# A change to a kernel

A Trainium2 kernel in Tile. Each change is traced through the code before it is run; then its result is given, and at the end why.

## The reference

~~~python
import jax, jax.numpy as jnp
from jax import lax
import numpy as np
D_MODEL = 2048
BATCH = 1
SEQ = 512
DEPTH = 1
HEAD_DIM = 128
N_HEADS_A = D_MODEL // 256
N_KV_A = max(1, N_HEADS_A // 4)
N_HEADS_B = D_MODEL // 256
GRID_W = 64
NA_ROWS = 8
NA_COLS = 16
Q_BLOCK = 128
ROPE_THETA = 10000.0
ROPE_AXIS_DIM = HEAD_DIM // 2
D_FF = -(-(8 * D_MODEL) // (3 * 256)) * 256
NORM_EPS = 1e-6
IN_SPLITS = (
    N_HEADS_A * HEAD_DIM,
    N_KV_A * HEAD_DIM,
    N_KV_A * HEAD_DIM,
    N_HEADS_B * HEAD_DIM,
    N_HEADS_B * HEAD_DIM,
    N_HEADS_B * HEAD_DIM,
    D_MODEL,
    D_MODEL,
)
D_IN = sum(IN_SPLITS)
kernel_name = "hybrid_gqa_natten_gated_encoder_block"
def rms_norm(x, w):
    xf = x.astype(jnp.float32)
    y = xf * lax.rsqrt(jnp.mean(xf * xf, axis=-1, keepdims=True) + NORM_EPS)
    return (y * w.astype(jnp.float32)).astype(x.dtype)
def axial_rope_tables(S):
    t = jnp.arange(S, dtype=jnp.int32)
    row = (t // GRID_W).astype(jnp.float32)
    col = (t % GRID_W).astype(jnp.float32)
    inv = ROPE_THETA ** (-jnp.arange(0, ROPE_AXIS_DIM, 2, dtype=jnp.float32) / ROPE_AXIS_DIM)
    ang = jnp.concatenate([row[:, None] * inv[None], col[:, None] * inv[None]], axis=-1)
    return jnp.cos(ang), jnp.sin(ang)
def apply_rope(x, cos, sin):
    xf = x.astype(jnp.float32).reshape(*x.shape[:-1], HEAD_DIM // 2, 2)
    x0, x1 = xf[..., 0], xf[..., 1]
    c = cos[None, :, None, :]
    s = sin[None, :, None, :]
    out = jnp.stack([x0 * c - x1 * s, x0 * s + x1 * c], axis=-1)
    return out.reshape(x.shape).astype(x.dtype)
def global_gqa(q, k, v):
    B, S, HQ, hd = q.shape
    KVH = k.shape[2]
    G = HQ // KVH
    nb = S // Q_BLOCK
    scale = hd ** -0.5
    qb = q.reshape(B, nb, Q_BLOCK, KVH, G, hd).transpose(1, 0, 2, 3, 4, 5)
    def one_block(qblk):
        s = jnp.einsum('bqkgd,bskd->bkgqs', qblk, k).astype(jnp.float32) * scale
        p = jax.nn.softmax(s, axis=-1).astype(v.dtype)
        return jnp.einsum('bkgqs,bskd->bqkgd', p, v)
    o = lax.map(one_block, qb)
    return o.transpose(1, 0, 2, 3, 4, 5).reshape(B, S, HQ * hd)
def neighbourhood_attention(q, k, v, rpb):
    B, S, H, hd = q.shape
    rows = S // GRID_W
    kr = min(NA_ROWS, rows)
    nk = kr * NA_COLS
    nb = S // Q_BLOCK
    scale = hd ** -0.5
    t = jnp.arange(S, dtype=jnp.int32)
    r = t // GRID_W
    col = t % GRID_W
    rs = jnp.clip(r - kr // 2, 0, rows - kr)
    cs = jnp.clip(col - NA_COLS // 2, 0, GRID_W - NA_COLS)
    key_r = rs[:, None, None] + jnp.arange(kr, dtype=jnp.int32)[None, :, None]
    key_c = cs[:, None, None] + jnp.arange(NA_COLS, dtype=jnp.int32)[None, None, :]
    shape3 = (S, kr, NA_COLS)
    idx = (key_r * GRID_W + key_c).reshape(nb, Q_BLOCK, nk)
    rel_r = jnp.broadcast_to(key_r - r[:, None, None] + (NA_ROWS - 1), shape3).reshape(nb, Q_BLOCK, nk)
    rel_c = jnp.broadcast_to(key_c - col[:, None, None] + (NA_COLS - 1), shape3).reshape(nb, Q_BLOCK, nk)
    qb = q.reshape(B, nb, Q_BLOCK, H, hd).transpose(1, 0, 2, 3, 4)
    def one_block(args):
        qblk, ib, rr, rc = args
        kb = k[:, ib]
        vb = v[:, ib]
        bias = rpb[:, rr, rc].astype(jnp.float32)
        s = jnp.einsum('bqhd,bqnhd->bhqn', qblk, kb).astype(jnp.float32) * scale + bias[None]
        p = jax.nn.softmax(s, axis=-1).astype(v.dtype)
        return jnp.einsum('bhqn,bqnhd->bqhd', p, vb)
    o = lax.map(one_block, (qb, idx, rel_r, rel_c))
    return o.transpose(1, 0, 2, 3, 4).reshape(B, S, H * hd)
def setup_inputs(seed: int = 0) -> dict:
    key = jax.random.key(seed)
    ks = jax.random.split(key, 20)
    f32 = jnp.float32
    D = D_MODEL
    def w(k, shape, fan_in):
        return jax.random.normal(k, shape, f32) * (fan_in ** -0.5)
    def gain(k, shape):
        return 1.0 + 0.05 * jax.random.normal(k, shape, f32)
    return {
        "x": jax.random.normal(ks[0], (BATCH, SEQ, D), f32),
        "c": jax.random.normal(ks[1], (BATCH, D), f32),
        "w_ada": w(ks[2], (DEPTH, D, 6 * D), D) * 0.5,
        "b_ada": 0.02 * jax.random.normal(ks[3], (DEPTH, 6 * D), f32),
        "norm1_w": gain(ks[4], (DEPTH, D)),
        "w_in": w(ks[5], (DEPTH, D, D_IN), D),
        "q_norm_w": gain(ks[6], (DEPTH, HEAD_DIM)),
        "k_norm_w": gain(ks[7], (DEPTH, HEAD_DIM)),
        "nat_rpb": 0.1 * jax.random.normal(ks[8], (DEPTH, N_HEADS_B, 2 * NA_ROWS - 1, 2 * NA_COLS - 1), f32),
        "w_oa": w(ks[9], (DEPTH, N_HEADS_A * HEAD_DIM, D), N_HEADS_A * HEAD_DIM),
        "w_ob": w(ks[10], (DEPTH, N_HEADS_B * HEAD_DIM, D), N_HEADS_B * HEAD_DIM),
        "w_out": w(ks[11], (DEPTH, D, D), D),
        "norm2_w": gain(ks[12], (DEPTH, D)),
        "w_ffn_gate": w(ks[13], (DEPTH, D, D_FF), D),
        "w_ffn_up": w(ks[14], (DEPTH, D, D_FF), D),
        "w_ffn_down": w(ks[15], (DEPTH, D_FF, D), D_FF),
        "final_w": gain(ks[16], (D,)),
    }
def reference(x, c, w_ada, b_ada, norm1_w, w_in, q_norm_w, k_norm_w, nat_rpb,
              w_oa, w_ob, w_out, norm2_w, w_ffn_gate, w_ffn_up, w_ffn_down, final_w):
    B, S, D = x.shape
    cos, sin = axial_rope_tables(S)
    offs = np.cumsum(IN_SPLITS)[:-1].tolist()
    c_act = jax.nn.silu(c)
    for l in range(DEPTH):
        mod = c_act @ w_ada[l] + b_ada[l]
        sh1, sc1, g1, sh2, sc2, g2 = [m[:, None, :] for m in jnp.split(mod, 6, axis=-1)]
        h = rms_norm(x, norm1_w[l]) * (1.0 + sc1) + sh1
        proj = h @ w_in[l]
        qa, ka, va, qb, kb, vb, ga, gb = jnp.split(proj, offs, axis=-1)
        qa = qa.reshape(B, S, N_HEADS_A, HEAD_DIM)
        ka = ka.reshape(B, S, N_KV_A, HEAD_DIM)
        va = va.reshape(B, S, N_KV_A, HEAD_DIM)
        qa = apply_rope(rms_norm(qa, q_norm_w[l]), cos, sin)
        ka = apply_rope(rms_norm(ka, k_norm_w[l]), cos, sin)
        ya = global_gqa(qa, ka, va)
        yb = neighbourhood_attention(
            qb.reshape(B, S, N_HEADS_B, HEAD_DIM),
            kb.reshape(B, S, N_HEADS_B, HEAD_DIM),
            vb.reshape(B, S, N_HEADS_B, HEAD_DIM),
            nat_rpb[l])
        merged = jax.nn.sigmoid(ga) * (ya @ w_oa[l]) + jax.nn.sigmoid(gb) * (yb @ w_ob[l])
        x = x + g1 * (merged @ w_out[l])
        h2 = rms_norm(x, norm2_w[l]) * (1.0 + sc2) + sh2
        ff = (jax.nn.silu(h2 @ w_ffn_gate[l]) * (h2 @ w_ffn_up[l])) @ w_ffn_down[l]
        x = x + g2 * ff
    return rms_norm(x, final_w)
_drawn_inputs = setup_inputs
def setup_inputs(seed=0):
    import zlib
    import numpy as np
    out = dict(_drawn_inputs(seed))
    spreads = {}
    factors = {'b_ada': 3.074,
     'norm1_w': 8.0,
     'q_norm_w': 8.0,
     'k_norm_w': 8.0,
     'nat_rpb': 8.0,
     'norm2_w': 3.782}
    for name, (base, spread) in spreads.items():
        noise = np.random.default_rng([zlib.crc32(name.encode()), seed]).standard_normal(out[name].shape)
        drawn = base * np.exp(spread * noise) if base else spread * noise
        out[name] = __import__('jax').numpy.asarray(drawn.astype(out[name].dtype))
    for name, factor in factors.items():
        out[name] = (out[name] * factor).astype(out[name].dtype)
    return out
~~~

## The kernel

This version passes the check below. Parts that the changes do not touch are left out, as marked.

~~~python
import itertools
from contextlib import ExitStack
import numpy as np
import concourse.bass as bass
import concourse.tile as tile
from concourse import mybir
from concourse._compat import with_exitstack
from concourse.masks import make_identity
F32 = mybir.dt.float32
F32R = mybir.dt.float32r
AF = mybir.ActivationFunctionType
ALU = mybir.AluOpType
AX = mybir.AxisListType
P = 128
D = 2048
T = 512
NT = T // P
KT = D // P
HD = 128
GRID_W = 64
ROWS = T // GRID_W
WIN = 16
HALF = WIN // 2
DFF = 5632
FT = DFF // P
EPS = 1e-6
SCALE = HD ** -0.5
NEG = -1.0e30
QA, KA, VA, QB, KB, VB, GA, GB = 0, 1024, 1280, 1536, 2560, 3584, 4608, 6656
RPB_R, RPB_C = 2 * ROWS - 1, 2 * WIN - 1
TB_PAD = 240
TB_LEN = 945
TB_RUN = 720
def token_order(a):
    n, d = a.shape
    return np.ascontiguousarray(a.reshape(ROWS, GRID_W, d).transpose(1, 0, 2)).reshape(n, d)
def grid_order(a):
    n, d = a.shape
    return np.ascontiguousarray(a.reshape(GRID_W, ROWS, d).transpose(1, 0, 2)).reshape(n, d)
SLICES = [(0, 1), (1, 2)] + [(k, k + 2) for k in range(2, KT, 2)]
# ... lines 41 to 52 left out
def window_masks():
    def block(i, b0, b1):
        m = np.full((P, (b1 - b0) * P), NEG, np.float32)
        for p in range(P):
            col = i * WIN + p // ROWS
            cs = min(max(col - HALF, 0), GRID_W - WIN)
            for kc in range((i + b0) * WIN, (i + b1) * WIN):
                if cs <= kc < cs + WIN:
                    o = (kc - (i + b0) * WIN) * ROWS
                    m[p, o:o + ROWS] = 0.0
        return m
    return np.concatenate([block(1, -1, 2), block(0, 0, 2), block(NT - 1, -1, 1)], axis=1)
@with_exitstack
def encoder_block(ctx: ExitStack, tc, xp, c, w_ada, b_ada, norm1_w, w_in, q_norm_w, k_norm_w, tb,
                  w_oa, w_ob, w_out, norm2_w, w_gate, w_up, w_down, final_w, rope, wmask, out):
    nc = tc.nc
    V, S, G = nc.vector, nc.scalar, nc.gpsimd
    const = ctx.enter_context(tc.tile_pool(name="const", bufs=1))
    small = ctx.enter_context(tc.tile_pool(name="small", bufs=4))
    ps = ctx.enter_context(tc.tile_pool(name="ps", bufs=1, space=bass.MemoryType.PSUM))
    edge = ctx.enter_context(tc.tile_pool(name="edge", bufs=1, side="right"))
    edge.tile([P, 56], F32, name="edge")
    wp = tc.alloc_tile_pool(name="wp", bufs=3, side="right")
    io = tc.alloc_tile_pool(name="io", bufs=3, side="right")
    wbufs = {"raw": 4, "w": 3, "pad": 0, "at": 0}
    def wtile(tag, at=None):
        at = wbufs["at"] if at is None else at
        return wp.tile([P, 1024 + wbufs["pad"]], F32R, tag=tag, name=tag, bufs=wbufs["w"])[:, at:at + 1024]
    dram = ctx.enter_context(tc.tile_pool(name="dram", bufs=1, space=bass.MemoryType.DRAM))
    def bank(tag):
        return ps.tile([P, 512], F32, tag=tag, name=tag, bufs={"mm": 4, "S": 2, "T": 1, "Y": 1}[tag])
    const.tile([P, 32], F32, name="left_edge")
    ident = const.tile([P, P], F32, name="ident")
    make_identity(nc, ident)
    ones = const.tile([P, P], F32, name="ones")
    V.memset(ones, 1.0)
    ones_r = const.tile([P, P], F32R, name="ones_r")
    V.tensor_copy(ones_r, ones)
    def split(hi, lo, src, eng=V):
        S.activation(hi, src, AF.Copy)
        eng.tensor_sub(lo, src, hi)
    def pair(pool, tag, width, bufs):
        return (pool.tile([P, width], F32R, tag=tag + "h", name=tag + "h", bufs=bufs),
                pool.tile([P, width], F32R, tag=tag + "l", name=tag + "l", bufs=bufs))
    def mm3(o, lh, ll, rh, rl, start, stop, **kw):
        nc.tensor.matmul(o, lh, rh, start=start, stop=False, **kw)
        nc.tensor.matmul(o, lh, rl, start=False, stop=False, **kw)
        nc.tensor.matmul(o, ll, rh, start=False, stop=stop, **kw)
    def unit(w, k0, nk, c0, ncol):
        raw = wp.tile([P, 1024], F32, tag="raw", name="raw", bufs=wbufs["raw"])
        r3 = raw[:, :nk * ncol].rearrange("p (k n) -> p k n", k=nk)
        nc.sync.dma_start(r3, w[k0 * P:(k0 + nk) * P, c0:c0 + ncol].rearrange("(k p) n -> p k n", p=P))
        return raw[:, :nk * ncol], r3
    def wsplit(w, k0, nk, c0, ncol, eng=V):
        raw, _ = unit(w, k0, nk, c0, ncol)
        hi, lo = wtile("whi"), wtile("wlo")
        split(hi[:, :nk * ncol], lo[:, :nk * ncol], raw, eng)
        v = lambda t: t[:, :nk * ncol].rearrange("p (k n) -> p k n", k=nk)
        return v(hi), v(lo)
    bg = []
    later = []
    def pump():
        while later:
            later.pop(0)()
        if bg:
            try:
                next(bg[0])
            except StopIteration:
                bg.pop(0)
                pump()
    def form1(ws, c0, g, xs, banks, evac, eng=V):
        nk = 8 // g
        n = len(xs)
        for k0 in range(0, n, nk):
            m = min(nk, n - k0)
            for w, bs in zip(ws, banks):
                hi, lo = wsplit(w, k0, m, c0, g * P, eng)
                for kk in range(m):
                    xh, xl = xs[k0 + kk]
                    for j in range(g):
                        sl = slice(j * P, (j + 1) * P)
                        mm3(bs[j], hi[:, kk, sl], lo[:, kk, sl], xh, xl, k0 + kk == 0, k0 + kk == n - 1)
                pump()
        for wi, bs in enumerate(banks):
            for j in range(g):
                evac(wi, j, bs[j])
    def form2(w, c0, xs, evac, r0=0, eng=V, tiles=range(NT)):
        n = len(xs)
        banks = {i: bank("mm") for i in tiles}
        for k0 in range(0, n, 2):
            m = min(2, n - k0)
            hi, lo = wsplit(w, r0 + k0, m, c0, 512, eng)
            for kk in range(m):
                xh, xl = xs[k0 + kk]
                for i in tiles:
                    sl = slice(i * P, (i + 1) * P)
                    mm3(banks[i], xh[:, sl], xl[:, sl], hi[:, kk], lo[:, kk], k0 + kk == 0, k0 + kk == n - 1)
            pump()
        for i in tiles:
            evac(i, banks[i])
    def rsqrt_mean(ssq, n, width):
        ms = small.tile([P, 24], F32, tag="ms", name="ms")[:, :width]
        r = small.tile([P, 24], F32, tag="rr", name="rr")[:, :width]
        t = small.tile([P, 24], F32, tag="rt", name="rt")[:, :width]
        V.tensor_scalar(ms, ssq, 1.0 / n, EPS, op0=ALU.mult, op1=ALU.add)
        S.activation(t, ms, AF.Sqrt)
        V.reciprocal(r, t)
        V.tensor_mul(t, r, r)
        V.tensor_mul(t, t, ms)
        V.tensor_scalar(t, t, -0.5, 1.5, op0=ALU.mult, op1=ALU.add)
        V.tensor_mul(r, r, t)
        return r
    def square(src, acc):
        junk = io.tile([P, 512], F32, tag="io", name="junk")
        S.activation(junk, src, AF.Square, accum_out=acc)
    def row_rstd(acc):
        ssq = small.tile([P, 1], F32, tag="ssq", name="ssq")
        V.reduce_sum(ssq, acc, axis=AX.X)
        return rsqrt_mean(ssq, D, 1)
    vrow = io.tile([P, 512], F32, tag="io", name="vrow")[:112, :P]
# ... lines 173 to 180 left out
    vec = const.tile([P, 112], F32, name="vec")
    V.tensor_copy(vec, vps[:, :112])
    cact = const.tile([P, KT], F32, name="cact")
# ... lines 184 to 186 left out
    s1 = const.tile([P, KT], F32, name="s1")
    t1 = const.tile([P, KT], F32, name="t1")
    s2 = const.tile([P, KT], F32, name="s2")
    t2 = const.tile([P, KT], F32, name="t2")
    accp = io
    def ada_units(cols, w, pool=None):
        nj = len(cols)
        nk = 1024 // (nj * w)
        for k0 in range(0, KT, nk):
            raw = (pool or wp).tile([P, 1024], F32, tag="raw", name="raw", bufs=5 if pool else wbufs["raw"])
            r4 = raw.rearrange("p (k c n) -> p k c n", k=nk, c=nj)
            for j, col in enumerate(cols):
                src = w_ada[k0 * P:(k0 + nk) * P, col:col + w]
                nc.sync.dma_start(r4[:, :, j], src.rearrange("(k p) n -> p k n", p=P))
            yield [(k0 + e, raw[:, e * nj * w:(e + 1) * nj * w]) for e in range(nk)]
    def ada_acc(cols, w, bias, pool=None):
        acc = accp.tile([P, 512], F32, tag="acc", name="acc", bufs=2)[:, :len(cols) * w]
        if bias:
            G.memset(acc, 0.0)
            nc.sync.dma_start(acc[0:1, :], b_ada[:, cols[0]:cols[0] + w])
        for parts in ada_units(cols, w, pool):
            for k, part in parts:
                if k == 0 and not bias:
                    V.tensor_scalar(acc, part, cact[:, k:k + 1], None, op0=ALU.mult)
                else:
                    V.scalar_tensor_tensor(acc, part, cact[:, k:k + 1], acc, op0=ALU.mult, op1=ALU.add)
            yield None
        yield acc
    def ada_done(y, k0, n, s, b_s, nw, t, b_t):
        sl = slice(k0, k0 + n)
        V.tensor_add(s[:, sl], y[:, :n], b_s[:, sl])
        V.tensor_add(t[:, sl], y[:, n:2 * n], b_t[:, sl])
        V.scalar_tensor_tensor(s[:, sl], s[:, sl], 1.0, nw[:, sl], op0=ALU.add, op1=ALU.mult)
    def ada_mod(sh, sc, k0, n, to, pool=None):
        for acc in ada_acc((sc + k0 * P, sh + k0 * P), n * P, False, pool):
            if acc is None:
                yield
        with tc.high_priority():
            y = bank("Y")
            for j in range(2 * n):
                nc.tensor.matmul(y[:, j:j + 1], acc[:, j * P:(j + 1) * P], ones[:, 0:1], start=True, stop=True)
            ada_done(y, k0, n, *to)
        yield
    def ada_gate(col, q, dst):
        for acc in ada_acc((col + q * 512,), 512, True):
            if acc is None:
                yield
        hi, lo = (io.tile([P, 512], F32R, tag="io", name="ada_s") for _ in range(2))
        split(hi, lo, acc)
        y = bank("Y")
        nc.tensor.matmul(y, ones_r, hi, start=True, stop=False)
        nc.tensor.matmul(y, ones_r, lo, start=False, stop=True)
        o = io.tile([P, 512], F32, tag="io", name="ada_o")
        V.tensor_copy(o[0:1, :], y[0:1, :])
        nc.sync.dma_start(dst[q], o[0:1, :])
        yield
    def rows(dst, src):
        for q in range(4):
            nc.sync.dma_start(dst[:, q * 512:(q + 1) * 512], src[q].partition_broadcast(P).rearrange("p o d -> p (o d)"))
    p_h = tc.alloc_tile_pool(name="p_h", bufs=1, side="left")
    xt = [[p_h.tile([P, 512], F32, tag=f"h{4 * q + i}h", name=f"xt{i}{q}") for q in range(4)]
          for i in range(NT)]
    p_q = tc.alloc_tile_pool(name="p_q", bufs=1, side="left")
    st = lambda dt: p_q.tile([P, 512], dt, tag="st", name="st", bufs=2 * NT)
    q_acc = [st(F32) for _ in range(NT)]
    rp = p_q.tile([P, NT, 2, HD], F32, name="rp")
    p_x = tc.alloc_tile_pool(name="p_x", bufs=1, side="right")
    g_acc = [p_x.tile([P, T], F32, name=f"g_acc{j}") for j in range(12)]
    ssq = p_x.tile([P, 64], F32, name="ssqx")[:, :NT]
    for i in range(NT):
        acc = small.tile([P, 4], F32, tag="acc4", name="acc4")
        bn = small.tile([P, 2, 6], F32, tag="bn", name="bn")
        mv = small.tile([P, 2], F32, tag="mv", name="mv")
# ... lines 260 to 270 left out
    xnT = [p_h.tile([P, T], F32, tag=f"h{k}l", name=f"xnT{k}") for k in range(KT)]
# ... lines 272 to 283 left out
    sg_a = [dram.tile([P, T], F32, name=f"sga{j}") for j in range(KT)]
    sg_b = [dram.tile([P, T], F32, name=f"sgb{j}") for j in range(KT)]
# ... lines 286 to 288 left out
    hT = []
# ... lines 290 to 302 left out
    def features(k0, k1):
        with tc.high_priority():
            for k in range(k0, k1):
                hf = io.tile([P, T], F32, tag="io", name="hf")
                S.activation(hf, xnT[k], AF.Identity, scale=s1[:, k:k + 1], bias=t1[:, k:k + 1])
                hT.append(pair(p_h, f"h{k}", T, 1))
                split(*hT[k], hf)
    A_ENDS, B_ENDS = (0, 1, 2, 4, 8, 12, 16), (0, 2, 6, 10, 14, 16)
    GROUPS = ((QA, q_acc, A_ENDS), (GA, g_acc[:4], A_ENDS), (GA + 512, g_acc[4:8], B_ENDS), (GA + 1024, g_acc[8:], B_ENDS))
# ... lines 312 to 318 left out
        hi, lo = wsplit(w_in, k0, len(ks), KA, 512)
# ... lines 320 to 360 left out
    for j in range(12):
        nc.sync.dma_start(sg_a[j], g_acc[j])
    p_x.release()
    def keep_gate(dst):
        def evac(w, j, b):
            o = io.tile([P, T], F32, tag="go", name="go", bufs=2)
            V.tensor_copy(o, b)
            nc.sync.dma_start(dst[j], o)
        return evac
    def gates(dst, base, j0, j1, eng=V):
        for j in range(j0, j1, 2):
            form1([w_in], base + j * P, 2, hT, [[bank("mm"), bank("mm")]], keep_gate(dst[j:]), eng)
    p_a = tc.alloc_tile_pool(name="p_a", bufs=1, side="right")
    nc.sync.dma_start(rp, rope.rearrange("p (i s d) -> p i s d", i=NT, s=2))
    nw = {}
    for nm, w in (("q", q_norm_w), ("k", k_norm_w)):
        nw[nm] = small.tile([P, HD], F32, tag=f"nw{nm}", name=f"nw{nm}", bufs=1)
        nc.sync.dma_start(nw[nm], w.partition_broadcast(P).rearrange("p o d -> p (o d)"))
    def head_ssq(src, nh, acc):
        for h in range(nh):
            junk = io.tile([P, 512], F32, tag="io", name="junk")[:, :HD]
            S.activation(junk, src[:, h * HD:(h + 1) * HD], AF.Square, accum_out=acc[:, h:h + 1])
    def norm_rope(src, nh, i, r, w, dst):
        n = nh * HD
        h3 = lambda a: a[:, :n].rearrange("p (h d) -> p h d", h=nh)
        bt = lambda a: a.unsqueeze(1).to_broadcast([P, nh, a.shape[1]])
        a, b, rot = (p_a.tile([P, 512], F32, tag="rt", name="rt", bufs=3) for _ in range(3))
        for h in range(nh):
            hs = slice(h * HD, (h + 1) * HD)
            V.scalar_tensor_tensor(b[:, hs], src[:, hs], r[:, h:h + 1], w, op0=ALU.mult, op1=ALU.mult)
        G.tensor_mul(h3(a), h3(b), bt(rp[:, i, 0, :]))
        for e in range(2):
            V.tensor_mul(h3(rot)[:, :, e::2], h3(b)[:, :, 1 - e::2], bt(rp[:, i, 1, e::2]))
        V.tensor_add(a[:, :n], a[:, :n], rot[:, :n])
        tp = bank("T")
        for h in range(nh):
            nc.tensor.transpose(tp[:, h * P:(h + 1) * P], a[:, h * HD:(h + 1) * HD], ident)
        hi, lo = (d.rearrange("p (h t) -> p h t", h=nh)[:, :, i * P:(i + 1) * P] for d in dst)
        split(hi, lo, h3(tp))
    kT = pair(p_a, "k", 2 * T, 1)
    def rstds(srcs, nh):
        ssq = small.tile([P, 16], F32, tag="ssq16", name="ssq16")[:, :NT * nh]
        for i, src in enumerate(srcs):
            head_ssq(src, nh, ssq[:, nh * i:nh * i + nh])
        r = rsqrt_mean(ssq, HD, NT * nh)
        return [r[:, nh * i:nh * i + nh] for i in range(NT)]
    vA = []
    for i, r in enumerate(rstds(kv, 2)):
        norm_rope(kv[i], 2, i, r, nw["k"], kT)
    q = pair(p_a, "q", 4 * T, 1)
    for i, r in enumerate(rstds(q_acc, 4)):
        norm_rope(q_acc[i], 4, i, r, nw["q"], q)
    for i in range(NT):
        v = st(F32R)
        vA.append((v[:, :256], v[:, 256:]))
        split(*vA[i], kv[i][:, 256:])
    y_d = [dram.tile([P, T], F32, name=f"y{h}") for h in range(16)]
    def keep_y(h, yb):
        o = io.tile([P, T], F32, tag="y", name="yo", bufs=2)
        S.activation(o, yb, AF.Copy)
        nc.sync.dma_start(y_d[h], o)
    def softmax(pool, src, scale, w, bufs=2):
        mx = small.tile([P, 1], F32, tag="mx", name="mx")
        V.reduce_max(mx, src, axis=AX.X)
        V.tensor_scalar(mx, mx, -scale, None, op0=ALU.mult)
        e = pool.tile([P, 512], F32, tag="e", name="e", bufs=bufs)[:, :w]
        sm = small.tile([P, 1], F32, tag="sm", name="sm")
        S.activation(e, src, AF.Exp, bias=mx, scale=scale, accum_out=sm)
        rs = small.tile([P, 1], F32, tag="rs", name="rs")
        V.reciprocal(rs, sm)
        V.tensor_scalar(e, e, rs, None, op0=ALU.mult)
        return e
    def att_a(h, q, j, kv):
        kh, kl = (t[:, kv * T:(kv + 1) * T] for t in kT)
        vs = slice(kv * HD, (kv + 1) * HD)
        pts = []
        for i in range(NT):
            if i % 2 == 0:
                pts.append(pair(p_a, "pt", 2 * T, 3))
            sl = slice(j * T + i * P, j * T + (i + 1) * P)
            sc = bank("S")
            mm3(sc, q[0][:, sl], q[1][:, sl], kh, kl, True, True)
            e = softmax(p_a, sc, SCALE, T)
            tp = bank("T")
            for k in range(NT):
                nc.tensor.transpose(tp[:, k * P:(k + 1) * P], e[:, k * P:(k + 1) * P], ident)
            hi, lo = (t.rearrange("p (k q) -> p k q", k=NT)[:, :, i % 2 * P:(i % 2 + 1) * P] for t in pts[-1])
            split(hi, lo, tp.rearrange("p (k q) -> p k q", k=NT))
        yb = bank("Y")
        for n, pt in enumerate(pts):
            ys = yb[:, n * 256:(n + 1) * 256]
            for k in range(NT):
                ks = slice(k * 256, (k + 1) * 256)
                mm3(ys, vA[k][0][:, vs], vA[k][1][:, vs], pt[0][:, ks], pt[1][:, ks], k == 0, k == NT - 1)
        keep_y(h, yb)
    for h in range(4):
        att_a(h, q, h, 0)
    q1 = [st(F32) for _ in range(NT)]
    form2(w_in, QA + 512, hT, lambda i, b: S.activation(q1[i], b, AF.Copy), eng=G)
    gates(sg_a, GA, 12, 16, G)
    q = pair(p_a, "q", 4 * T, 1)
    for i, r in enumerate(rstds(q1, 4)):
        norm_rope(q1[i], 4, i, r, nw["q"], q)
    for h in range(4):
        att_a(4 + h, q, h, 1)
    p_a.release()
    p_q.release()
    bg.extend(ada_mod(3 * D, 4 * D, k, 2, (s2, b_sc2, n2, t2, b_sh2)) for k in range(0, KT, 2))
    gates(sg_b, GB, 0, 8, G)
    p_b = tc.alloc_tile_pool(name="p_b", bufs=1, side="right")
    msk = p_b.tile([P, 7 * P], F32, name="msk")
    nc.sync.dma_start(msk, wmask)
    KR = [(0, 2), (0, 3), (1, 4), (2, 4)]
    MS = [3 * P, 0, 0, 5 * P]
    def bias_of(h):
        raw = p_b.tile([P, 768], F32, tag="braw", name="braw", bufs=1)[:, :TB_RUN]
# ... lines 477 to 479 left out
        bm = p_b.tile([P, 7 * P], F32, tag="bm", name="bm", bufs=2)
# ... lines 481 to 487 left out
    def att_b(h, q, k, v, vs):
        bm = bias_of(h)
        pt = [t.rearrange("p (k q) -> p k q", k=NT) for t in pair(p_b, "pt", NT * T, 1)]
        for i in range(NT):
            sl = slice(i * P, (i + 1) * P)
            k0, k1 = KR[i]
            w = (k1 - k0) * P
            sc = bank("S")
            ks = slice(k0 * P, k1 * P)
            mm3(sc[:, :w], q[0][:, sl], q[1][:, sl], k[0][:, ks], k[1][:, ks], True, True)
            s = p_b.tile([P, 384], F32, tag="sb", name="sb", bufs=2)[:, :w]
            V.scalar_tensor_tensor(s, sc[:, :w], SCALE, bm[:, MS[i]:MS[i] + w], op0=ALU.mult, op1=ALU.add)
            e = softmax(p_b, s, 1.0, w, 3)
            tp = bank("T")
            for j in range(k1 - k0):
                nc.tensor.transpose(tp[:, j * P:(j + 1) * P], e[:, j * P:(j + 1) * P], ident)
            split(pt[0][:, k0:k1, sl], pt[1][:, k0:k1, sl], tp[:, :w].rearrange("p (k q) -> p k q", q=P))
        yb = bank("Y")
        qr = {0: (0, 2), 1: (0, 3), 2: (1, 4), 3: (2, 4)}
        for n, kk in enumerate((1, 2, 0, 3)):
            a, b = qr[kk]
            qs = slice(a * P, b * P)
            mm3(yb[:, qs], v[kk][0][:, vs], v[kk][1][:, vs], pt[0][:, kk, qs], pt[1][:, kk, qs],
                n == 0, n == NT - 1, skip_group_check=True)
        keep_y(8 + h, yb)
    g1_d = [dram.tile([1, 512], F32, name=f"g1d{q}") for q in range(4)]
    g2_d = [dram.tile([1, 512], F32, name=f"g2d{q}") for q in range(4)]
    for half in range(2):
        v = [pair(p_b, "v", 512, NT) for _ in range(NT)]
        form2(w_in, VB + half * 512, hT, lambda i, b: split(*v[i], b))
        for hp in range(2):
            h0 = half * 4 + hp * 2
            qk = [pair(p_b, "qk", T, 6) for _ in range(4)]
            form1([w_in], QB + h0 * HD, 2, hT, [[bank("mm"), bank("mm")]], lambda w, j, b: split(*qk[j], b))
            form1([w_in], KB + h0 * HD, 2, hT, [[bank("mm"), bank("mm")]], lambda w, j, b: split(*qk[2 + j], b))
            for j in range(2):
                att_b(h0 + j, qk[j], qk[2 + j], v, slice((hp * 2 + j) * HD, (hp * 2 + j + 1) * HD))
    bg.extend(ada_gate(2 * D, q, g1_d) for q in range(4))
    bg.extend(ada_gate(5 * D, q, g2_d) for q in range(4))
    gates(sg_b, GB, 8, KT)
    p_b.release()
    p_h.release()
    gpool = tc.alloc_tile_pool(name="gpool", bufs=1, side="left")
    gate = gpool.tile([P, D], F32, name="gate1")
    accp = gpool
    p_m = tc.alloc_tile_pool(name="p_m", bufs=1, side="left")
    mT = [pair(p_m, f"m{k}", T, 1) for k in range(KT)]
    p_y = tc.alloc_tile_pool(name="p_y", bufs=1, side="right")
    yT = [pair(p_y, f"y{k}", T, 1) for k in range(KT)]
    for h in range(KT):
        yr = wp.tile([P, 1024], F32, tag="raw", name="yr", bufs=4)[:, :T]
        nc.sync.dma_start(yr, y_d[h])
        split(*yT[h], yr)
    def gated(src, dst):
        def evac(w, j, b):
            g = io.tile([P, T], F32, tag="io", name="g")
            nc.sync.dma_start(g, src[j])
            S.activation(g, g, AF.Sigmoid)
            o = p_y.tile([P, T], F32, tag="o", name="o", bufs=4)
            V.tensor_mul(o, g, b)
            dst.append(o)
        return evac
    for j in range(0, KT, 2):
        ma, mb = [], []
        form1([w_oa], j * P, 2, yT[:8], [[bank("mm"), bank("mm")]], gated(sg_a[j:], ma))
        form1([w_ob], j * P, 2, yT[8:], [[bank("mm"), bank("mm")]], gated(sg_b[j:], mb))
        for e in range(2):
            V.tensor_add(ma[e], ma[e], mb[e])
            split(*mT[j + e], ma[e])
    p_y.release()
    io.release()
    wp.release()
    wp = tc.alloc_tile_pool(name="wf", bufs=1, side="right", reuse_waits="tile")
    io = tc.alloc_tile_pool(name="io2", bufs=3, side="right", reuse_waits="tile")
    wbufs.update(raw=5, w=5, pad=64)
    x2_d = dram.tile([P, NT, D], F32, name="x2d")
    p_r = tc.alloc_tile_pool(name="p_r", bufs=1, side="right", reuse_waits="tile")
    x2 = [p_r.tile([P, D], F32, tag=f"x{i}", name=f"x{i}") for i in range(NT)]
    sq2 = [small.tile([P, 4], F32, tag=f"sq{i}", name=f"sq{i}", bufs=1) for i in range(NT)]
    n3 = [p_r.tile([P, 512], F32, tag=f"n{i}", name=f"n{i}") for i in range(NT)]
    def load_x():
        rows(gate, g1_d)
        for i in range(NT):
            nc.sync.dma_start(x2[i], xp[i * P:(i + 1) * P, :])
    later.append(load_x)
    def residual(cc, g, ssq, eng, keep=None):
        cs = slice(cc * 512, (cc + 1) * 512)
        def evac(i, b):
            o = io.tile([P, 512], F32, tag="io", name="ro")
            V.tensor_mul(o, b, g[:, cs])
            eng.tensor_add(x2[i][:, cs], x2[i][:, cs], o)
            if ssq:
                square(x2[i][:, cs], ssq[i][:, cc:cc + 1])
            if keep is not None:
                nc.sync.dma_start(keep[:, i, cs], x2[i][:, cs])
        return evac
    for cc in range(3):
        form2(w_out, cc * 512, mT, residual(cc, gate, sq2, G, x2_d))
    for pr in ((0, 1), (2, 3)):
        form2(w_out, 3 * 512, mT, lambda i, b: residual(3, gate, sq2, V if i % 2 else G, x2_d)(i, b), tiles=pr)
        for i in pr:
            r = row_rstd(sq2[i])
            lo3, hi1 = x2[i][:, :1536], x2[i][:, 1536:]
            if i % 2:
                S.activation(n3[i], hi1, AF.Copy, scale=r)
                S.activation(lo3, lo3, AF.Copy, scale=r)
            else:
                V.tensor_scalar(lo3, lo3, r, None, op0=ALU.mult)
                V.tensor_scalar(n3[i], hi1, r, None, op0=ALU.mult)
    while bg:
        pump()
    p_m.release()
    gpool.release()
    ORDER = (1, 2, 3, 5, 6, 7, 4)
    HALVES = ((1,), (2, 3), (5, 6), (7, 4)), ((1,), (2, 4), (5, 6), (7, 3))
    BANK = {1: "mm", 2: "mm", 3: "mm", 5: "mm", 6: "S", 7: "S", 4: "Y"}
    def form_pool(name, side):
        return tc.alloc_tile_pool(name=name, bufs=1, side=side, reuse_waits="tile")
    def half(t, n=2):
        return t.rearrange("p (a q n) -> p a q n", q=2, n=256) if n == 2 else t.rearrange("p (q n) -> p q n", q=2)
    def split7(parts, tiles, kinds):
        d = {}
        for (src, views), (hi, lo), rs in zip(parts, tiles, kinds):
            split(hi, lo, src)
            for r, v in zip(rs, views):
                d[r] = (v(hi), v(lo))
        return d
    def wforms(w, k0, c0):
        rt = []
        for a in range(2):
            raw, r3 = unit(w, k0 + 2 * a, 2, c0, 512)
            rt.append((raw, r3[:, :, :256], r3[:, :, 256:]))
        (_, b11, b12), (r1, b21, b22) = rt
        ta = wp.tile([P, 1024], F32, tag="ta", name="ta", bufs=2)
        tb = wp.tile([P, 1024], F32, tag="tb", name="tb", bufs=1)
        t1, t2_ = (half(ta)[:, a] for a in range(2))
        t3, t4 = (half(tb)[:, a] for a in range(2))
        V.tensor_sub(t1, b12, b11)
        V.tensor_sub(t2_, b22, t1)
        V.tensor_sub(t3, b22, b12)
        V.tensor_sub(t4, t2_, b21)
        hl = [[wtile(t) for t in ("whi", "wlo")] for _ in range(4)]
        col = lambda e: lambda t: t.rearrange("p (q n) -> p q n", q=2)[:, :, e * 256:(e + 1) * 256]
        blk = lambda e: lambda t: half(t)[:, e]
        g0 = [t[:, :512].rearrange("p (q n) -> p q n", q=2) for t in hl[0]]
        return split7(((b11, (lambda t: t,)), (r1, (col(0), col(1))), (ta, (blk(0), blk(1))), (tb, (blk(0), blk(1)))),
                      [g0] + hl[1:], HALVES[0])
    def xforms(pool, e, o, full=False):
        sa = wp.tile([P, 1024], F32, tag="ta", name="sa", bufs=2)
        sb = wp.tile([P, 1024], F32, tag="tb", name="sb", bufs=1)
        a11, a21 = e[:, :512], e[:, 512:]
        a12, a22 = o[:, :512], o[:, 512:]
        V.tensor_add(sa[:, :512], a21, a22)
        V.tensor_sub(sa[:, 512:], sa[:, :512], a11)
        G.tensor_sub(sb[:, :512], a11, a21)
        G.tensor_sub(sb[:, 512:], a12, sa[:, 512:])
        tl = [[pool.tile([P, 512 if n == 0 else 1024], F32R, tag=f"x{n}{t}", name=f"x{n}{t}") for t in "hl"]
              for n in range(4)]
        blk = lambda n: lambda t: t[:, n * 512:(n + 1) * 512].rearrange("p (q n) -> p q n", q=2)
        d = {}
        if full:
            h21 = [wtile(t, 0)[:, :512] for t in ("whi", "wlo")]
            split(*tl[0], a11)
            split(*h21, a21)
            split(*tl[1], o)
            d["21"] = tuple(blk(0)(t) for t in h21)
            for n, rs in ((0, (1,)), (1, (2, 4))):
                for j, r in enumerate(rs):
                    d[r] = tuple(blk(j)(t) for t in tl[n])
            d.update(split7(((sa, (blk(0), blk(1))), (sb, (blk(0), blk(1)))), tl[2:], HALVES[1][2:]))
            return d
        return split7(((a11, (blk(0),)), (o, (blk(0), blk(1))), (sa, (blk(0), blk(1))), (sb, (blk(0), blk(1)))),
                      tl, HALVES[1])
    def group7(wsrc, xs, order, dst):
# ... lines 662 to 674 left out
        with tc.high_priority():
            p1 = io.tile([P, 512], F32, tag="io", name="p1").rearrange("p (c n) -> p c n", c=2)
# ... lines 677 to 683 left out
            V.tensor_sub(d21, d21, p[4])
    wbufs["at"] = 16
    SU = KT // 4
    FU = FT // 4
    f_x = [form_pool(f"f{n}", "left") for n in range(3)]
    def raw_tile(name):
        return wp.tile([P, 1024], F32, tag="raw", name=name, bufs=wbufs["raw"])
    turn = itertools.cycle("SST")
    def h2_unit(s):
        eo = [raw_tile("eo") for _ in range(2)]
        for a in range(2):
            for q in range(2):
                k = 4 * s + 2 * a + q
                tp = bank(next(turn) if s < 2 else "T")
                for i in range(NT):
                    src = n3[i][:, (k - 12) * P:(k - 11) * P] if k >= 12 else x2[i][:, k * P:(k + 1) * P]
                    nc.tensor.transpose(tp[:, i * P:(i + 1) * P], src, ident)
                S.activation(half(eo[a])[:, :, q], tp.rearrange("p (t n) -> p t n", t=2), AF.Identity,
                             scale=s2[:, k:k + 1], bias=t2[:, k:k + 1])
        return eo
    hx = {}
    ff_d = [dram.tile([P, 2048], F32, name=f"ffd{n}") for n in range(FU)]
# ... lines 706 to 727 left out
    def c_tile():
        c = c_p.tile([P, 2048], F32, tag="c", name="c", bufs=3)
        return c, c.rearrange("p (a t q n) -> p a t q n", a=2, t=2, q=2)
    for n in range(FU):
# ... lines 732 to 743 left out
        for a in range(2):
            sl = slice(a * 1024, (a + 1) * 1024)
            V.tensor_mul(cs[1][:, sl], cs[1][:, sl], cs[0][:, sl])
        (nc.sync if n < FU - 1 else nc.scalar).dma_start(ff_d[n], cs[1])
    c_p.release()
    f3.release()
    for p in f_x[::-1]:
        p.release()
    wbufs["at"] = 0
    def reload():
        nonlocal x2, g2
        x2 = [p_c.tile([P, D], F32, name=f"xr{i}") for i in range(NT)]
        g2 = p_c.tile([P, D], F32, name="g2")
        rows(g2, g2_d)
        for i in range(NT):
            nc.sync.dma_start(x2[i], x2_d[:, i])
    p_c = form_pool("p_c", "right")
    g2 = None
    later.append(reload)
    p_fl = form_pool("p_fl", "left")
    p_f = form_pool("p_f", "left")
    class Tokens:
        def __init__(self, t):
            self.t = t
        def __getitem__(self, ix):
            t, c = divmod(ix[1].start // P, 2)
            return self.t[:, t, c * P:(c + 1) * P]
    class FF:
        def __init__(self, pool, u0, n):
            self.pool, self.u0, self.n, self.pairs = pool, u0, n, {}
        def __len__(self):
            return 4 * self.n
        def __getitem__(self, k):
            j, q = divmod(k, 2)
            if j not in self.pairs:
# ... lines 779 to 781 left out
                hl = [self.pool.tile([P, 1024], F32R, tag=f"f{j}{t}", name=f"f{j}{t}") for t in "hl"]
# ... lines 783 to 793 left out
    sq3 = [small.tile([P, 4], F32, tag=f"sq{i}", name=f"sq3{i}", bufs=1) for i in range(NT)]
    p_l = form_pool("p_l", "left")
    fw = p_l.tile([P, D], F32, name="fw")
# ... lines 797 to 799 left out
        hi, lo = pair(p_l, f"w{cc}", 4 * 512, 1)
# ... lines 801 to 805 left out
    for i in range(NT):
# ... lines 807 to 815 left out
        for cc in range(4):
            cs = slice(cc * 512, (cc + 1) * 512)
            V.scalar_tensor_tensor(x2[i][:, cs], x2[i][:, cs], r, fw[:, cs], op0=ALU.mult, op1=ALU.mult)
            nc.sync.dma_start(out[i * P:(i + 1) * P, cs], x2[i][:, cs])
    p_l.release()
    p_fl.release()
    p_c.release()
    io.release()
    wp.release()
def kernel(x, c, w_ada, b_ada, norm1_w, w_in, q_norm_w, k_norm_w, nat_rpb, w_oa, w_ob, w_out, norm2_w,
           w_ffn_gate, w_ffn_up, w_ffn_down, final_w):
    import concourse.bacc as bacc
    from concourse.bass_utils import run_bass_kernel_spmd
    f = np.ascontiguousarray
    nh = nat_rpb.shape[1]
    flat = np.asarray(nat_rpb)[0].transpose(0, 2, 1).reshape(nh, -1)
    tb = np.zeros((nh, ROWS, TB_LEN), nat_rpb.dtype)
    for r in range(ROWS):
        tb[:, r, TB_PAD - 7 + r:TB_PAD - 7 + r + RPB_R * RPB_C] = flat
    tb = tb.reshape(nh * ROWS, TB_LEN)
    arrays = {
        "xp": token_order(np.asarray(x)[0]), "c": f(c), "w_ada": f(w_ada[0]), "b_ada": f(b_ada),
        "norm1_w": f(norm1_w), "w_in": f(w_in[0]), "q_norm_w": f(q_norm_w), "k_norm_w": f(k_norm_w), "tb": tb,
        "w_oa": f(w_oa[0]), "w_ob": f(w_ob[0]), "w_out": f(w_out[0]), "norm2_w": f(norm2_w),
        "w_gate": f(w_ffn_gate[0]), "w_up": f(w_ffn_up[0]), "w_down": f(w_ffn_down[0]), "final_w": f(final_w),
        "rope": rope_tables(), "wmask": window_masks(),
    }
    nc = bacc.Bacc("TRN2", target_bir_lowering=False, num_devices=1, dynamic_dma_scratch_size=1024)
    aps = {n: nc.dram_tensor(f"in_{n}", a.shape, mybir.dt.from_np(a.dtype), kind="ExternalInput").ap()
           for n, a in arrays.items()}
    out = nc.dram_tensor("out_0", (T, D), F32, kind="ExternalOutput").ap()
    with tile.TileContext(nc) as tc:
        encoder_block(tc, **aps, out=out)
    r = run_bass_kernel_spmd(nc, [{f"in_{n}": a for n, a in arrays.items()}], core_ids=[0])
    return grid_order(np.asarray(r.results[0]["out_0"]))[None]
~~~

## The check

Each version is built for the chip and then run in the instruction-level simulator with its race detector on. The run must end, and the outputs must be finite and agree with the reference within bounds. A version can fail by a data race, a semaphore race, a deadlock, NaN or inf, wrong values, a read of memory that it has not written, or a refusal by the build. The simulator fills memory that was never written with NaN and refuses most reads of bytes that still belong to an earlier tile. Tile gives a tile its slot at its first write; tiles of one tag take their slots in the order in which the code first writes them, while other ready work may be reordered; a deadlock over slots is found when the kernel is built. The race detector takes semaphore waits and drains, with what follows from them, as order. Queue order serves between TensorE's matmuls and transposes, except in the row-tile case below; on another engine it does not order a compute instruction's write after an earlier compute instruction's read, whatever the distance. It also counts as data races, when nothing orders them, two engines on one PSUM bank and 32-partition quadrant, reads included; two matmuls from different row tiles of one tiling mode into one bank and quadrant; and two Pool instructions in which different Q7 cores both read or both write the same 16 partitions, the cores being counted from each operand's start partition. A wait on an engine's compute instruction covers its earlier compute instructions. Most reads of SBUF or PSUM bytes last written under another tensor's name are refused, padding included.

## Change 1, to the kernel above

~~~diff
--- before.py
+++ after.py
@@ -1,5 +1,7 @@
+import collections
+import functools
 import itertools
-from contextlib import ExitStack
+from contextlib import ExitStack, nullcontext
 import numpy as np
 import concourse.bass as bass
 import concourse.tile as tile
@@ -74,10 +76,20 @@
     edge.tile([P, 56], F32, name="edge")
     wp = tc.alloc_tile_pool(name="wp", bufs=3, side="right")
     io = tc.alloc_tile_pool(name="io", bufs=3, side="right")
-    wbufs = {"raw": 4, "w": 3, "pad": 0, "at": 0}
+    aside = tc.alloc_tile_pool(name="aside", bufs=2, side="right")
+    wbufs = {"raw": 4, "w": 3, "at": 0}
+    wq = None
+    taken = collections.Counter()
+    def buffer(tag, shape, dt, first, name=None):
+        more = {"raw": 1, "whi": 2, "wlo": 2}[tag] if wq else 0
+        taken[tag] += 1
+        n = taken[tag] % (first + more)
+        return (wp if n < first else wq).tile(shape, dt, tag=tag, name=name or tag, bufs=first if n < first else more)
+    def raw_tile(name="raw"):
+        return buffer("raw", [P, 1024], F32, wbufs["raw"], name)
     def wtile(tag, at=None):
         at = wbufs["at"] if at is None else at
-        return wp.tile([P, 1024 + wbufs["pad"]], F32R, tag=tag, name=tag, bufs=wbufs["w"])[:, at:at + 1024]
+        return buffer(tag, [P, 1024 + 64], F32R, wbufs["w"])[:, at:at + 1024]
     dram = ctx.enter_context(tc.tile_pool(name="dram", bufs=1, space=bass.MemoryType.DRAM))
     def bank(tag):
         return ps.tile([P, 512], F32, tag=tag, name=tag, bufs={"mm": 4, "S": 2, "T": 1, "Y": 1}[tag])
@@ -99,7 +111,7 @@
         nc.tensor.matmul(o, lh, rl, start=False, stop=False, **kw)
         nc.tensor.matmul(o, ll, rh, start=False, stop=stop, **kw)
     def unit(w, k0, nk, c0, ncol):
-        raw = wp.tile([P, 1024], F32, tag="raw", name="raw", bufs=wbufs["raw"])
+        raw = raw_tile()
         r3 = raw[:, :nk * ncol].rearrange("p (k n) -> p k n", k=nk)
         nc.sync.dma_start(r3, w[k0 * P:(k0 + nk) * P, c0:c0 + ncol].rearrange("(k p) n -> p k n", p=P))
         return raw[:, :nk * ncol], r3
@@ -112,7 +124,7 @@
     bg = []
     later = []
     def pump():
-        while later:
+        if later:
             later.pop(0)()
         if bg:
             try:
@@ -188,12 +200,12 @@
     t1 = const.tile([P, KT], F32, name="t1")
     s2 = const.tile([P, KT], F32, name="s2")
     t2 = const.tile([P, KT], F32, name="t2")
-    accp = io
+    accp = aside
     def ada_units(cols, w, pool=None):
         nj = len(cols)
         nk = 1024 // (nj * w)
         for k0 in range(0, KT, nk):
-            raw = (pool or wp).tile([P, 1024], F32, tag="raw", name="raw", bufs=5 if pool else wbufs["raw"])
+            raw = pool.tile([P, 1024], F32, tag="raw", name="raw", bufs=5) if pool else raw_tile()
             r4 = raw.rearrange("p (k c n) -> p k c n", k=nk, c=nj)
             for j, col in enumerate(cols):
                 src = w_ada[k0 * P:(k0 + nk) * P, col:col + w]
@@ -221,7 +233,9 @@
         for acc in ada_acc((sc + k0 * P, sh + k0 * P), n * P, False, pool):
             if acc is None:
                 yield
-        with tc.high_priority():
+        if pool is None:
+            yield
+        with tc.high_priority() if pool else nullcontext():
             y = bank("Y")
             for j in range(2 * n):
                 nc.tensor.matmul(y[:, j:j + 1], acc[:, j * P:(j + 1) * P], ones[:, 0:1], start=True, stop=True)
@@ -233,6 +247,7 @@
                 yield
         hi, lo = (io.tile([P, 512], F32R, tag="io", name="ada_s") for _ in range(2))
         split(hi, lo, acc)
+        yield
         y = bank("Y")
         nc.tensor.matmul(y, ones_r, hi, start=True, stop=False)
         nc.tensor.matmul(y, ones_r, lo, start=False, stop=True)
@@ -363,7 +378,7 @@
     p_x.release()
     def keep_gate(dst):
         def evac(w, j, b):
-            o = io.tile([P, T], F32, tag="go", name="go", bufs=2)
+            o = aside.tile([P, T], F32, tag="go", name="go")
             V.tensor_copy(o, b)
             nc.sync.dma_start(dst[j], o)
         return evac
@@ -388,7 +403,7 @@
         for h in range(nh):
             hs = slice(h * HD, (h + 1) * HD)
             V.scalar_tensor_tensor(b[:, hs], src[:, hs], r[:, h:h + 1], w, op0=ALU.mult, op1=ALU.mult)
-        G.tensor_mul(h3(a), h3(b), bt(rp[:, i, 0, :]))
+        V.tensor_mul(h3(a), h3(b), bt(rp[:, i, 0, :]))
         for e in range(2):
             V.tensor_mul(h3(rot)[:, :, e::2], h3(b)[:, :, 1 - e::2], bt(rp[:, i, 1, e::2]))
         V.tensor_add(a[:, :n], a[:, :n], rot[:, :n])
@@ -404,19 +419,28 @@
             head_ssq(src, nh, ssq[:, nh * i:nh * i + nh])
         r = rsqrt_mean(ssq, HD, NT * nh)
         return [r[:, nh * i:nh * i + nh] for i in range(NT)]
+    def normed(srcs, nh, w, dst):
+        rs = rstds(srcs, nh)
+        for i, r in enumerate(rs):
+            norm_rope(srcs[i], nh, i, r, w, dst)
+            yield
+    def values():
+        for i in range(NT):
+            v = st(F32R)
+            vA.append((v[:, :256], v[:, 256:]))
+            split(*vA[i], kv[i][:, 256:])
+            if i % 2:
+                yield
     vA = []
-    for i, r in enumerate(rstds(kv, 2)):
-        norm_rope(kv[i], 2, i, r, nw["k"], kT)
     q = pair(p_a, "q", 4 * T, 1)
-    for i, r in enumerate(rstds(q_acc, 4)):
-        norm_rope(q_acc[i], 4, i, r, nw["q"], q)
-    for i in range(NT):
-        v = st(F32R)
-        vA.append((v[:, :256], v[:, 256:]))
-        split(*vA[i], kv[i][:, 256:])
+    bg.extend([normed(kv, 2, nw["k"], kT), normed(q_acc, 4, nw["q"], q), values()])
+    q1 = [st(F32) for _ in range(NT)]
+    form2(w_in, QA + 512, hT, lambda i, b: S.activation(q1[i], b, AF.Copy))
+    while bg:
+        pump()
     y_d = [dram.tile([P, T], F32, name=f"y{h}") for h in range(16)]
     def keep_y(h, yb):
-        o = io.tile([P, T], F32, tag="y", name="yo", bufs=2)
+        o = aside.tile([P, T], F32, tag="y", name="yo")
         S.activation(o, yb, AF.Copy)
         nc.sync.dma_start(y_d[h], o)
     def softmax(pool, src, scale, w, bufs=2):
@@ -455,18 +479,17 @@
         keep_y(h, yb)
     for h in range(4):
         att_a(h, q, h, 0)
-    q1 = [st(F32) for _ in range(NT)]
-    form2(w_in, QA + 512, hT, lambda i, b: S.activation(q1[i], b, AF.Copy), eng=G)
-    gates(sg_a, GA, 12, 16, G)
     q = pair(p_a, "q", 4 * T, 1)
-    for i, r in enumerate(rstds(q1, 4)):
-        norm_rope(q1[i], 4, i, r, nw["q"], q)
+    bg.append(normed(q1, 4, nw["q"], q))
+    gates(sg_a, GA, 12, 16)
+    while bg:
+        pump()
     for h in range(4):
         att_a(4 + h, q, h, 1)
     p_a.release()
     p_q.release()
     bg.extend(ada_mod(3 * D, 4 * D, k, 2, (s2, b_sc2, n2, t2, b_sh2)) for k in range(0, KT, 2))
-    gates(sg_b, GB, 0, 8, G)
+    gates(sg_b, GB, 0, 8)
     p_b = tc.alloc_tile_pool(name="p_b", bufs=1, side="right")
     msk = p_b.tile([P, 7 * P], F32, name="msk")
     nc.sync.dma_start(msk, wmask)
@@ -524,20 +547,21 @@
                 att_b(h0 + j, qk[j], qk[2 + j], v, slice((hp * 2 + j) * HD, (hp * 2 + j + 1) * HD))
     bg.extend(ada_gate(2 * D, q, g1_d) for q in range(4))
     bg.extend(ada_gate(5 * D, q, g2_d) for q in range(4))
+    p_b.release()
+    p_y = tc.alloc_tile_pool(name="p_y", bufs=1, side="right", reuse_waits="tile")
+    yT = [pair(p_y, f"y{k}", T, 1) for k in range(KT)]
+    def attended(h):
+        yr = raw_tile("yr")[:, :T]
+        nc.sync.dma_start(yr, y_d[h])
+        split(*yT[h], yr)
+    later.extend(functools.partial(attended, h) for h in range(KT))
     gates(sg_b, GB, 8, KT)
-    p_b.release()
     p_h.release()
     gpool = tc.alloc_tile_pool(name="gpool", bufs=1, side="left")
     gate = gpool.tile([P, D], F32, name="gate1")
     accp = gpool
     p_m = tc.alloc_tile_pool(name="p_m", bufs=1, side="left")
     mT = [pair(p_m, f"m{k}", T, 1) for k in range(KT)]
-    p_y = tc.alloc_tile_pool(name="p_y", bufs=1, side="right")
-    yT = [pair(p_y, f"y{k}", T, 1) for k in range(KT)]
-    for h in range(KT):
-        yr = wp.tile([P, 1024], F32, tag="raw", name="yr", bufs=4)[:, :T]
-        nc.sync.dma_start(yr, y_d[h])
-        split(*yT[h], yr)
     def gated(src, dst):
         def evac(w, j, b):
             g = io.tile([P, T], F32, tag="io", name="g")
@@ -555,21 +579,19 @@
             V.tensor_add(ma[e], ma[e], mb[e])
             split(*mT[j + e], ma[e])
     p_y.release()
-    io.release()
-    wp.release()
-    wp = tc.alloc_tile_pool(name="wf", bufs=1, side="right", reuse_waits="tile")
-    io = tc.alloc_tile_pool(name="io2", bufs=3, side="right", reuse_waits="tile")
-    wbufs.update(raw=5, w=5, pad=64)
+    aside.release()
+    wq = tc.alloc_tile_pool(name="wq", bufs=1, side="right", reuse_waits="tile")
     x2_d = dram.tile([P, NT, D], F32, name="x2d")
     p_r = tc.alloc_tile_pool(name="p_r", bufs=1, side="right", reuse_waits="tile")
     x2 = [p_r.tile([P, D], F32, tag=f"x{i}", name=f"x{i}") for i in range(NT)]
     sq2 = [small.tile([P, 4], F32, tag=f"sq{i}", name=f"sq{i}", bufs=1) for i in range(NT)]
     n3 = [p_r.tile([P, 512], F32, tag=f"n{i}", name=f"n{i}") for i in range(NT)]
-    def load_x():
-        rows(gate, g1_d)
-        for i in range(NT):
-            nc.sync.dma_start(x2[i], xp[i * P:(i + 1) * P, :])
-    later.append(load_x)
+    def load_x(i):
+        if i == 0:
+            rows(gate, g1_d)
+        nc.sync.dma_start(x2[i], xp[i * P:(i + 1) * P, :])
+    later.append(lambda: None)
+    later.extend(functools.partial(load_x, i) for i in range(NT))
     def residual(cc, g, ssq, eng, keep=None):
         cs = slice(cc * 512, (cc + 1) * 512)
         def evac(i, b):
@@ -618,8 +640,8 @@
             raw, r3 = unit(w, k0 + 2 * a, 2, c0, 512)
             rt.append((raw, r3[:, :, :256], r3[:, :, 256:]))
         (_, b11, b12), (r1, b21, b22) = rt
-        ta = wp.tile([P, 1024], F32, tag="ta", name="ta", bufs=2)
-        tb = wp.tile([P, 1024], F32, tag="tb", name="tb", bufs=1)
+        ta = wq.tile([P, 1024], F32, tag="ta", name="ta", bufs=2)
+        tb = wq.tile([P, 1024], F32, tag="tb", name="tb", bufs=1)
         t1, t2_ = (half(ta)[:, a] for a in range(2))
         t3, t4 = (half(tb)[:, a] for a in range(2))
         V.tensor_sub(t1, b12, b11)
@@ -633,8 +655,8 @@
         return split7(((b11, (lambda t: t,)), (r1, (col(0), col(1))), (ta, (blk(0), blk(1))), (tb, (blk(0), blk(1)))),
                       [g0] + hl[1:], HALVES[0])
     def xforms(pool, e, o, full=False):
-        sa = wp.tile([P, 1024], F32, tag="ta", name="sa", bufs=2)
-        sb = wp.tile([P, 1024], F32, tag="tb", name="sb", bufs=1)
+        sa = wq.tile([P, 1024], F32, tag="ta", name="sa", bufs=2)
+        sb = wq.tile([P, 1024], F32, tag="tb", name="sb", bufs=1)
         a11, a21 = e[:, :512], e[:, 512:]
         a12, a22 = o[:, :512], o[:, 512:]
         V.tensor_add(sa[:, :512], a21, a22)
@@ -686,8 +708,6 @@
     SU = KT // 4
     FU = FT // 4
     f_x = [form_pool(f"f{n}", "left") for n in range(3)]
-    def raw_tile(name):
-        return wp.tile([P, 1024], F32, tag="raw", name=name, bufs=wbufs["raw"])
     turn = itertools.cycle("SST")
     def h2_unit(s):
         eo = [raw_tile("eo") for _ in range(2)]
@@ -750,16 +770,15 @@
     for p in f_x[::-1]:
         p.release()
     wbufs["at"] = 0
-    def reload():
-        nonlocal x2, g2
-        x2 = [p_c.tile([P, D], F32, name=f"xr{i}") for i in range(NT)]
-        g2 = p_c.tile([P, D], F32, name="g2")
-        rows(g2, g2_d)
-        for i in range(NT):
-            nc.sync.dma_start(x2[i], x2_d[:, i])
+    def reload(i):
+        if i == 0:
+            x2[:] = [p_c.tile([P, D], F32, name=f"xr{i}") for i in range(NT)]
+            rows(g2, g2_d)
+        nc.sync.dma_start(x2[i], x2_d[:, i])
     p_c = form_pool("p_c", "right")
-    g2 = None
-    later.append(reload)
+    g2 = p_c.tile([P, D], F32, name="g2")
+    later.append(lambda: None)
+    later.extend(functools.partial(reload, i) for i in range(NT))
     p_fl = form_pool("p_fl", "left")
     p_f = form_pool("p_f", "left")
     class Tokens:
@@ -820,6 +839,7 @@
     p_l.release()
     p_fl.release()
     p_c.release()
+    wq.release()
     io.release()
     wp.release()
 def kernel(x, c, w_ada, b_ada, norm1_w, w_in, q_norm_w, k_norm_w, nat_rpb, w_oa, w_ob, w_out, norm2_w,
~~~

### Trace

1. The hunks in the diff's order.
   - Imports: `collections`, `functools`, `nullcontext`.
   - Pools: a new `aside` pool (bufs 2), `buffer`/`raw_tile`/`wtile` that spread `raw`, `whi`, `wlo` over `wp` and later `wq`, and tiles of 1088 columns from the start.
   - `unit` and `ada_units` take `raw_tile`.
   - `pump` pops one `later` item per call instead of all.
   - `accp = aside`; `ada_mod` gains a yield when `pool is None`, and no priority there; `ada_gate` gains a yield after `split`.
   - `keep_gate` and `keep_y` use `aside`; the `norm_rope` multiply moves from Pool to Vector.
   - Normalisation and `vA` become generators, pumped inside the `QA + 512` `form2` and in the `while bg` loop after it; `q1` is filled earlier.
   - Second `q`: pumped inside `gates(sg_a, GA, 12, 16)`; Pool splits go to Vector.
   - `p_y` and `yT` move before the last gates, with `attended` in `later`.
   - `wp`/`io` persist, `wq` is added, `load_x` is split by tile, `ta`/`tb` move to `wq`, `reload` is split and `wq` is released before `io` and `wp`.

2. Slots in `buffer`. With `wq` None, `more` is 0, so `n < first` always holds and only `wp` is used, 4 raw and 3+3 split slots. With `wq` set, raw cycles over 5 (4 in `wp`, 1 in `wq`) and `whi`/`wlo` over 5 (3 and 2). Each tag in each pool has a constant `bufs`. The slices stay inside 1088 columns: at 16, 16+1024 = 1040. This closes.

3. Space in the last phase. Old: raw 20480, splits 10×4352 = 43520, `ta`/`tb` 12288, `io2` 6144, together 82432 bytes. New: `wp` 16384+26112, `io` 6144, `wq` 4096+17408+12288, together 82432. They are equal. Earlier phases grow by 6×256 = 1536 bytes for the padding; `aside` holds the two-slot `acc`, `go` and `y` that `io` held. A full sum for the early phases cannot be formed, as lines are left out.

4. Question: can `st` deadlock? `form2` at `QA + 512` has 16/2 = 8 pumps: four advance `normed(kv)`, four `normed(q_acc)`. Then `q1` is first written, then `values()` writes `v`. If `kv` also lives in `st` (its allocation is left out), `v[0]` needs a slot while `kv` holds four and `q1` four. The reads of `q1` in `rstds` and in the multiply of `q1[0]` into `b` need only `io`, small and `rt` slots, none of which waits on `vA`, so a `q1` slot may come free by reordering. The printed lines do not establish a cycle; this stays open as a minor risk.

5. The Vector multiply in `norm_rope` reads SBUF only, `b` and `rp`, all starting at partition 0, so the operand is legal and the dependence on `b` is tracked. The removed Pool splits have the same operands on Vector.

6. `attended`: `gates(sg_b, GB, 8, KT)` runs four `form1` calls, each with `nk = 4`, `n = 16`, so four pumps; 16 pumps for 16 items. A `StopIteration` calls `pump()` again and may pop one more. All 16 `yT` splits are therefore issued before the `w_oa` loop reads `yT`, and `y_d` was written by `keep_y` earlier. Closed.

7. Question: does the extra yield per generator still let `g1_d` be written before `load_x` reads it? Steps per generator must be counted.
   - `ada_mod`, two columns of width 256: `nk = 1024 // (2 * 256)` = 2, so 8 units and 8 yields; the added `if pool is None: yield` makes 9, the last makes 10. Eight generators take 80 pumps (72 before).
   - `ada_gate`, width 512: `nk` = 2, again 8 yields; the added yield after `split` is the 9th; the matmuls and `nc.sync.dma_start(dst[q], o[0:1, :])` run in the 10th step. Four take 40 pumps for `g1_d` (36 before).
   - A finished generator costs no pump of its own, because `pump()` recurses into the next one.

8. Pumps available, starting from an empty `bg` (`while bg: pump()` precedes it).
   - `gates(sg_b, GB, 0, 8)`: 4×4 = 16.
   - Each `half`: `form2` 8, then two `hp` of two `form1`, 4 each, so 16; 24 per half, 48 in both. Total 64.
   - `gates(sg_b, GB, 8, KT)`: 16. Total 80, so the `ada_mod` generators end exactly here.
   - The merge loop: `yT[:8]` and `yT[8:]` have n = 8, two pumps each, four per `j`, eight values of `j`: 32. Total 112.
   So pumps 81 to 112 give the gates 32 steps: `g1d0`, `g1d1`, `g1d2` finish at 90, 100 and 110, and the generator for `g1d3` has taken two of its ten steps.

9. The `w_out` phase: `later` holds `lambda: None`, then `load_x(0)` to `load_x(3)`. Pump 113 (first of the `cc = 0` `form2`) pops the empty item and advances `g1d3` to step 3. Pump 114 pops `load_x(0)` before it touches `bg`; this calls `rows(gate, g1_d)`, whose loop over `q in range(4)` reads `src[3]`. The write of `g1_d[3]` is traced only in step 10 of its generator, pump 120.

10. Question: could anything else have written `g1d3`? It is a fresh DRAM tile, `dram.tile([1, 512], F32, name=f"g1d{q}")`, and only `ada_gate` writes it. Dependencies follow traced order, so the load at pump 114 has no writer to wait for. The old counts resolve: 72 + 36 = 108, below 113, so the old `load_x` read complete rows. The two added yields push the last write from 108 to 120.

11. Consequence: columns 1536 to 2047 of `gate` come from bytes never written. `residual(3, ...)` multiplies by them, so NaN would follow if the read itself were let through.

12. Remaining places. `x2` tiles are loaded by pumps 114 to 117, before the `cc = 0` evacuation after pump 120. `g2_d` is complete through `while bg: pump()` before `p_m.release()`. `ada_gate` takes its `acc` from `gpool`, as `accp` is rebound before pump 81, so `aside.release()` has no late `acc` user.

13. Forecast: the certain fault, on every schedule, is the read of `g1_d[3]` traced six pumps before its only write. The expected first symptom is a read of memory never written; a build refusal for a tile without a slot, or NaN downstream, are the alternatives. The `st` question of step 4 is only possible.

Verdict before the run: it reads memory that it has not written, or goes out of bounds (chance of passing: 4 in 100).

### Result

The version produced NaN or inf.

~~~text
NonfiniteError: g1d3_4705 has 65536 nan elements, 100%
~~~

## Trying a fix

Step 9 found this: `rows(gate, g1_d)` reads `g1_d[3]` at pump 114 and its only write comes at pump 120. The message's `g1d3` is that DRAM row; 65536 is 128 partitions times 512 columns, the whole broadcast.

~~~diff
--- before.py
+++ after.py
@@ -587,4 +587,6 @@
     sq2 = [small.tile([P, 4], F32, tag=f"sq{i}", name=f"sq{i}", bufs=1) for i in range(NT)]
     n3 = [p_r.tile([P, 512], F32, tag=f"n{i}", name=f"n{i}") for i in range(NT)]
+    while len(bg) > 4:
+        pump()
     def load_x(i):
         if i == 0:
~~~

After the merge loop `bg` holds the `g1d3` generator and four for `g2_d`. The loop runs the remaining eight steps, and a ninth call retires it and starts the first `g2_d` generator, taking the second `acc` slot. `later` is empty there, so nothing is popped early. Both added yields stay. The remaining risks are a fault in values or races that the NaN hid, for instance in the staggered `reload`, whose consumers are left out. Chance of passing: 80 in 100.

The patched version passed the check.

The pass confirms the missing order: the added loop traces the last write of `g1_d` before `load_x(0)`; the patched version was not run on a chip. It cures the fault and keeps both added yields. It gives up spreading the last eight `g1d3` steps over `form2` pumps. Another place is `rows`: its fourth row could be loaded by a later item, since only `residual(3, ...)` needs it. The staggered `reload` passed as part of the whole version, not alone.

## Why change 1 failed

The deciding rule is write before read in program order: Tile takes dependencies in traced order, so a load traced before its only writer waits for nothing. It comes from the code, and the runs bear it out. Before the change, shorter generators put the write at pump 108 and the load at 113. A chip would be harmed too (not run): by the code no write precedes the load, so leftover bytes would scale the last 512 columns.

The trace in hindsight. The forecast named the right fault, but the verdict expected a refused read of unwritten memory, and the check reported NaN or inf. Steps 7 to 10 decided it and hold, and their counts recount the same. Step 13 has the fault right but the symptom wrong, since it placed NaN downstream and only among the alternatives. The NaN showed at the broadcast read itself, before the multiply in `residual` that step 11 pointed to. The doubt in step 4 rested on the left-out allocation of `kv`; the failing version was built and ran as far as this read, and the patched version passed, so no slot cycle was found. The space total that step 3 could not form is settled the same way: the build found room.

To carry over. When a yield is added to a generator that a shared pump advances, recount the pumps up to its last write against the pump at which the reader is issued, because Tile orders a load only after writes already traced.
